# Forward pass of a hybrid transformer with a mixture-of-experts layer

A Trainium2 kernel in Tile, and a series of changes to it. Each change is traced through the code, then its result is given.

The kernel runs 256 tokens, held as two tiles of 128 rows, through mixers, feed-forward layers, eight routed experts and attention layers. Each fp32 weight half is fetched by `load`, split by ScalarE, VectorE and GpSimd into `whi` and `wlo` tiles, and multiplied on PE with three matmuls per k. `mm` calls `tick` after each half; `tick` runs the callbacks left with `later`, prepares the next half with `advance`, and moves a side generator such as `gather`. `phase` keeps PE in program order, and both calls of `experts` in `moe` also keep DVE, Activation and Pool in program order. Tokens beyond an expert's 128 places go through `overflow`, which reruns all experts inside a `tc.If` with its own weight tiles in `self.slow`.

## The inputs

The reference program's inputs, by name, type and shape:

~~~text
x: float32 [1, 256, 1024]
norm_mix: float32 [2, 1024]
w_in: float32 [2, 1024, 3336]
attn_f_bias: float32 [2, 8]
q_norm_gain: float32 [2, 64]
k_norm_gain: float32 [2, 64]
conv_w: float32 [2, 3, 256]
hgrn_lb_logits: float32 [2, 256]
mix_out_gain: float32 [2, 1024]
w_out: float32 [2, 1024, 1024]
norm_ffn: float32 [2, 1024]
ffn_w_gate: float32 [1, 1024, 3584]
ffn_w_up: float32 [1, 1024, 3584]
ffn_w_down: float32 [1, 3584, 1024]
moe_router_w: float32 [1, 1024, 8]
moe_router_b: float32 [1, 8]
moe_w_gate: float32 [1, 8, 1024, 3584]
moe_w_up: float32 [1, 8, 1024, 3584]
moe_w_down: float32 [1, 8, 3584, 1024]
ln1_g_2: float32 [2, 1024]
w_in_2: float32 [2, 1024, 6048]
a_q_norm_2: float32 [2, 64]
a_k_norm_2: float32 [2, 64]
b_lambda_2: float32 [2, 4, 32]
b_subln_2: float32 [2, 64]
c_q_norm_2: float32 [2, 384]
c_kv_norm_2: float32 [2, 256]
c_w_uq_2: float32 [2, 384, 768]
c_w_ukv_2: float32 [2, 256, 1024]
w_branch_2: float32 [2, 3, 512, 1024]
w_out_2: float32 [2, 1024, 1024]
ln2_g_2: float32 [2, 1024]
w_ff1_2: float32 [2, 1024, 4096]
w_ff2_2: float32 [2, 4096, 1024]
final_g_2: float32 [1024]
~~~

## The kernel

This version passes the check below. Parts that the changes do not touch are left out, as marked.

~~~python
import math
from contextlib import ExitStack, contextmanager, nullcontext
import numpy as np
import concourse.bacc as bacc
import concourse.bass as bass
import concourse.tile as tile
from concourse import mybir
from concourse.bass_utils import run_bass_kernel_spmd
F32 = mybir.dt.float32
F32R = mybir.dt.float32r
BF16 = mybir.dt.bfloat16
I32 = mybir.dt.int32
U8 = mybir.dt.uint8
AF = mybir.ActivationFunctionType
OP = mybir.AluOpType
AX = mybir.AxisListType
PSUM = bass.MemoryType.PSUM
DEPTH, SEQ, D, NT = 2, 256, 1024, 2
D_FF, D_FF_2, NE, CAP = 3584, 4096, 8, 128
EPS, TINY = 1e-6, 1e-30
P = 128
PE = mybir.EngineType.PE
BLOCK1_CHUNKS = [[(2312, 2568), (1536, 1544)], [(2568, 2824), (3080, 3336)], [(512, 1024)], [(0, 512)],
                 [(1024, 1536)], [(1544, 1800), (2056, 2312)], [(1800, 2056), (2824, 3080)]]
GQA_ORDER = [4 * kv + j for j in range(4) for kv in range(2)]
DIFF_ORDER = [2 * (4 * i + r) + c for i in range(2) for c in range(2) for r in range(4)]
# ... lines 27 to 31 left out
SUB, LEVELS, PRE = 0, 7, 8
def pack(w, chunks, nk, k_outer=False):
    units = []
    cols = [np.concatenate([w[:, a:b] for a, b in c], axis=1) if len(c) > 1 else w[:, c[0][0]:c[0][1]]
            for c in chunks]
    ng = w.shape[0] // (nk * P)
    order = ([(c, g) for g in range(ng) for c in range(len(cols))] if k_outer
             else [(c, g) for c in range(len(cols)) for g in range(ng)])
    for c, g in order:
        u = cols[c][g * nk * P:(g + 1) * nk * P].reshape(nk, P, -1).transpose(1, 0, 2)
        units.append(u.reshape(P, -1))
    return np.concatenate(units, axis=0)
def even(n, width):
    return [[(i, i + width)] for i in range(0, n, width)]
def columns(v):
    return np.ascontiguousarray(v.reshape(-1, P).T)
def angles(pos, dim, theta):
    frac = np.arange(0, dim, 2, dtype=np.float32) / np.float32(dim)
    inv = (np.float64(theta) ** -frac.astype(np.float64)).astype(np.float32)
    ang = (pos.astype(np.float32)[:, None] * inv[None, :]).astype(np.float64)
    return np.cos(ang).astype(np.float32), np.sin(ang).astype(np.float32)
# ... lines 53 to 79 left out
def layout(a):
# ... lines 81 to 118 left out
    for k, n in (("wmg", "moe_w_gate"), ("wmu", "moe_w_up"), ("wmd", "moe_w_down")):
        for e in range(NE):
            w = a[n][0, e]
            d[f"{k}{e}"] = pack(w, even(w.shape[1], 512), 4, k == "wmd")
    d["x"] = np.ascontiguousarray(a["x"][0])
    return d
RAW, PARTS = 4, 5
KN = {"na": 3, "nm": 3, "sk": 1, "pb": 1, "fa": 4, "g0": 3, "n0": 3, "n1": 3, "gr": 0.3, "fw": 1, "u1": 0, "u2": 1, "u34": (1, 0),"em": 1, "eh": 3, "sc": 1, "h": 2, "pm": 0.5, "pa": 0.5, "pe": 0.25, "pf": 0, "dc": 5, "fin": 4, "qk": 5, "ya": 4, "rH": 1.6, "dH": 1, "rF": 0.75, "dF": 2, "low": 5, "axk": 7, "axq": 7, "qb": 5, "qc": 4, "kc": 3, "dB": 3, "dC": 3, "mT": 2, "y2": 3, "yd": 5, "rA": 0.63, "rB": 0.95, "rC": 0.48}
OTHERS = {mybir.EngineType.DVE, mybir.EngineType.Activation, mybir.EngineType.Pool}
class Emitter:
    def __init__(self, ctx, tc, dram):
        self.ctx, self.tc, self.nc, self.A = ctx, tc, tc.nc, dram
        pool = lambda name, **k: ctx.enter_context(tc.tile_pool(name=name, bufs=1, **k))
        self.cp, self.xp = pool("const"), pool("xpool")
        self.wp, self.sm = pool("weights"), pool("small")
        self.plan, self.parts_of, self.on_pool, self.hold, self.skip = [], {}, False, False, 0
        self.spare, self.slow, self.pending, self.ready, self.side, self.rate, self.credit = [], None, [], {}, None, 0.0, 0.0
        self.ps, self.rows = pool("psum", space=PSUM), pool("rows")
        self.started, self.gain, self.following = None, None, ()
        self.setup()
    lb, oml, first = (), (), []
    def setup(self):
        nc, cp, A = self.nc, self.cp, self.A
        self.x = []
        for t in range(NT):
            x = self.xp.tile([P, D], F32, name=f"x{t}")
            nc.sync.dma_start(x, A["x"][t * P:(t + 1) * P, :])
            self.x.append(x)
        self.col = cp.tile([P, A["p_col"].shape[1]], F32, name="col")
        nc.scalar.dma_start(self.col, A["p_col"])
        self.ident = cp.tile([P, P], F32, name="ident")
        sq = cp.tile([P, 4, P], F32, name="sq")
# ... lines 151 to 154 left out
        self.prow = cp.tile([P, n], F32, name="row")
        def rest():
            nc.sync.dma_start(self.prow, A["p_row"].broadcast_to([P, n]))
            nc.sync.dma_start(sq, sq_in[:, 1:, :])
        self.identr = cp.tile([P, P], F32R, name="identr")
        nc.vector.tensor_copy(self.identr, self.ident)
        self.load_rest = rest
        self.nhalf = cp.tile([P, 16], F32, name="nhalf")
# ... lines 163 to 175 left out
    def phase(self, name, pieces=1, extra=0, probs=4, share=0.0):
        with self.tc.tile_pool(name=name, bufs=1, reuse_waits="tile") as pool, self.tc.manual_schedule(engines={PE}):
            self.pieces, self.extra, self.extra_pool, self.loads, self.probs = pieces, extra, pool, 0, probs
            self.pool_share, self.spare = share, []
            yield pool
    def unit(self, src, nk, n):
        raw = self.load(src, nk * n)
        return self.unit_parts(raw, nk, n, self.on_pool)
    def load(self, src, n):
# ... lines 185 to 188 left out
        elif i < RAW:
            raw = self.wp.tile([P, 1024], F32, name="raw", bufs=RAW)
        elif i < RAW + self.extra:
            raw = self.extra_pool.tile([P, 1024], F32, name="rawx", bufs=self.extra)
        else:
            raw = self.spare[i - RAW - self.extra]
        self.nc.sync.dma_start(raw[:, :n], src)
        return raw
    def unit_parts(self, raw, nk, n, on_pool=False):
        nc, wp = self.nc, self.wp
        if self.slow:
            hi, lo = (v[:, self.loads % 2, :] for v in self.slow[1:])
        else:
            hi, lo = (wp.tile([P, 1024], F32R, name=g, bufs=PARTS) for g in ("whi", "wlo"))
        size = nk * n
        cut = 0 if on_pool else int(size * (1 - self.pool_share)) // P * P
        for i, j in ((0, cut), (cut, size)) if self.pieces == 2 else ((0, size),):
            nc.scalar.activation(hi[:, i:j], raw[:, i:j], AF.Copy)
        for engine, i, j in ((nc.vector, 0, cut), (nc.gpsimd, cut, size)):
            if i < j:
                engine.tensor_sub(lo[:, i:j], raw[:, i:j], hi[:, i:j].bitcast(F32))
        return tuple(v[:, :nk * n].rearrange("p (k n) -> p k n", k=nk) for v in (hi, lo))
    def whalf(self, name, i, h, nk=4, n=512):
        if (name, i, h) in self.parts_of:
            return self.parts_of.pop((name, i, h))
        k = -(-nk // 2)
        a, b = ((0, k), (k, nk))[h]
        if (name, i, h) in self.ready:
            return self.unit_parts(self.ready.pop((name, i, h)), b - a, n, self.on_pool)
        return self.unit(self.A[name][i * P:(i + 1) * P, a * n:b * n], b - a, n)
    def follow(self, plan):
        self.plan, self.hold = list(plan)[::-1], False
        for i in range(PARTS - 1):
            self.advance()
    def advance(self, on_pool=False):
        if self.skip:
            self.skip -= 1
        elif self.plan:
            key = self.plan.pop()
            self.on_pool = on_pool
            self.parts_of[key] = self.whalf(*key)
            self.on_pool = False
    def wunit(self, name, i, nk=4, n=512):
        return [self.whalf(name, i, h, nk, n) for h in range(2)]
    def mm(self, out, X, k0, ts, W, first, last, c0=0, n=None):
        nc = self.nc
        xh, xl = X
        W = [(wh, wl, k) for wh, wl in W for k in range(wh.shape[1])]
        for i, (wh, wl, k) in enumerate(W):
            w = slice(c0, c0 + (wh.shape[2] if n is None else n))
            f, l = first and i == 0, last and i == len(W) - 1
            a, b = xh[:, k0 + i, ts], xl[:, k0 + i, ts]
            h, o = wh[:, k, w], wl[:, k, w]
            nc.tensor.matmul(out, a, h, start=f, stop=False)
            nc.tensor.matmul(out, a, o, start=False, stop=False)
            nc.tensor.matmul(out, b, h, start=False, stop=l)
            if k == wh.shape[1] - 1:
                self.tick()
    def psum(self, name, bufs):
        return self.ps.tile([P, 512], F32, name=name, bufs=bufs)
    def split(self, src, dh, dl, gain=None):
        nc = self.nc
        if gain is None:
            nc.scalar.activation(dh, src, AF.Copy)
            nc.vector.tensor_sub(dl, src, dh.bitcast(F32))
        else:
            nc.scalar.activation(dh, src, AF.Copy, scale=gain)
            nc.vector.scalar_tensor_tensor(dl, src, gain, dh.bitcast(F32), op0=OP.mult, op1=OP.subtract)
    def transpose_split(self, src, X, k0, ts, gain=None):
        nc = self.nc
        n = len(src)
        p = self.psum("tp", 2).rearrange("p (k n) -> p k n", k=4)
        for i, s in enumerate(src):
            nc.tensor.transpose(p[:, i, :], s, self.ident)
        if gain is None:
            self.split(p[:, :n, :], X[0][:, k0:k0 + n, ts], X[1][:, k0:k0 + n, ts])
        else:
            for i in range(n):
                self.split(p[:, i, :], X[0][:, k0 + i, ts], X[1][:, k0 + i, ts], gain[:, i:i + 1])
    def rstd(self, ss, n, width):
        nc, sm = self.nc, self.sm
        ms = sm.tile([P, 16], F32, name="ms", bufs=4)
        r = sm.tile([P, 16], F32, name="rs", bufs=4)
        nc.vector.tensor_scalar(ms[:, :n], ss, 1.0 / width, EPS, op0=OP.mult, op1=OP.add)
        nc.gpsimd.tensor_tensor(r[:, :n], ms[:, :n], self.nhalf[:, :n], op=OP.pow)
        return r[:, :n]
    def row(self, t, shape=(P, D), dt=F32):
        return self.rows.tile(list(shape), dt, name=f"row{t}", bufs=1)
    def gain_row(self, i):
        g = self.rows.tile([P, D], F32, name="gain", bufs=1)
        self.nc.scalar.dma_start(g, self.A["p_gain"][i:i + 1, :].broadcast_to([P, D]))
        return g
    def row_rms(self, src, dst, gain):
        nc, sm = self.nc, self.sm
        ss = sm.tile([P, 2], F32, name="ss2", bufs=2)
        ms = sm.tile([P, 2], F32, name="ms2", bufs=2)
# ... lines 285 to 292 left out
    def group_rms(self, src, g, pool, dst, dwidth=64):
        nc = self.nc
        n = g * dwidth
        sq = pool.tile([P, 512], F32, name="grpsq", bufs=1)[:, :n]
        sq = sq.rearrange("p (g d) -> p g d", g=g)
        ss = self.sm.tile([P, 16], F32, name="gss", bufs=2)[:, :g]
        nc.scalar.activation(sq, src, AF.Square)
        nc.vector.tensor_reduce(ss, sq, axis=AX.X, op=OP.add)
        r = self.rstd(ss, g, dwidth)
        nc.vector.tensor_tensor(dst, src, r.unsqueeze(2).to_broadcast([P, g, dwidth]), op=OP.mult)
    def xT(self, name="xT"):
        return tuple(self.xp.tile([P, 8, SEQ], F32R, name=name + s, bufs=1) for s in "hl")
    def norm_tile(self, t, X, gain):
        r = self.row_rms(self.x[t], self.row(t), gain)
        def out():
            for q in range(2):
                self.transpose_split([r[:, (4 * q + i) * P:(4 * q + i + 1) * P] for i in range(4)], X, 4 * q,
                                     self.tok(t))
        return r, out
    def fetch_gain(self):
        if self.following:
            self.gain = self.gain_row(self.following[0])
    def start_norm(self):
        if self.following and self.following[1]:
            X = self.xT()
            r, out = self.norm_tile(0, X, self.gain)
            self.later(out, KN["n0"])
            self.started = X, r
    def norm_T(self, i, after=3):
        if self.started:
            (X, r0), self.started = self.started, None
        else:
            if self.gain is None:
                self.gain = self.gain_row(i)
            X = self.xT()
            r0, out = self.norm_tile(0, X, self.gain)
            out()
        r1, out = self.norm_tile(1, X, self.gain)
        self.later(out, after)
        self.gain = None
        return X, [r0, r1]
    def tok(self, t):
        return slice(t * P, (t + 1) * P)
    def gemm(self, X, name, i, nk=4, n=512, groups=2, bank=("mm", 2)):
        W = [self.wunit(name, i * groups + g, nk, n) for g in range(groups)]
        for t in range(NT):
            p = self.psum(*bank)[:, :n]
            for g in range(groups):
                self.mm(p, X, g * nk, self.tok(t), W[g], g == 0, g == groups - 1)
            yield t, p
    def later(self, fn, after=1):
        if after == 0:
            return fn()
        self.pending.append([after, fn])
    def tick(self, all_of_them=False):
        ahead = not all_of_them and not self.hold
        if ahead and not KN["pb"]:
            self.advance()
        due = []
        for p in self.pending:
            p[0] -= 1
            if p[0] <= 0 or all_of_them:
                due.append(p)
        self.pending = [p for p in self.pending if p not in due]
        for p in due:
            p[1]()
        if ahead and KN["pb"]:
            self.advance()
        if not all_of_them:
            self.credit += self.rate
            while self.side and self.credit >= 1:
                self.credit -= 1
                self.step()
    def step(self):
        if next(self.side, self) is self:
            self.side = None
    def alongside(self, steps, rate, delay=0):
        self.side, self.rate, self.credit = steps, rate, -rate * delay
    def drain(self):
        while self.side:
            self.step()
    def add_out(self, acc, t, n):
        c = slice(n * 512, (n + 1) * 512)
        self.nc.vector.tensor_add(self.x[t][:, c], acc, self.x[t][:, c])
    def out_gemm(self, Y, name, parts=((0, 1), (2, 3)), last=True, before=None):
        if last:
            self.fetch_gain()
        for qs in parts:
            W = [[self.whalf(name, q // 2 * 2 + n, q % 2) for q in qs] for n in range(2)]
# ... lines 382 to 391 left out
    def ffn(self, X, pool, chunks, up_fn, down):
        acc = [[self.psum("acc", 4) for _ in range(2)] for _ in range(NT)]
        def do_down(c, H):
            W = [self.wunit(down, c * 2 + n) for n in range(2)]
            for t in range(NT):
                for n in range(2):
                    self.mm(acc[t][n], H, 0, self.tok(t), W[n], c == 0, c == chunks - 1)
                    if c == chunks - 1:
                        self.add_out(acc[t][n], t, n)
                if t == 0 and c == chunks - 1:
                    self.start_norm()
        self.fetch_gain()
        prev = None
        for c in range(chunks):
            H = tuple(pool.tile([P, 4, SEQ], F32R, name="hT" + s, bufs=2) for s in "hl")
            for t, h in up_fn(c):
                self.later(lambda t=t, h=h, H=H: self.transpose_split(
                    [h[:, i * P:(i + 1) * P] for i in range(4)], H, 0, self.tok(t)), KN["h"])
            if prev is not None:
                do_down(c - 1, prev)
            prev = H
        self.tick(True)
        do_down(chunks - 1, prev)
    def dense_ffn(self, l):
        nc = self.nc
        with self.phase(f"ffn{l}", extra=5, share=KN["pf"]) as pool:
            X, _ = self.norm_T(2 * l + 1)
            def up(c):
                G = []
                for t, p in self.gemm(X, "wfg", c):
                    g = pool.tile([P, 512], F32, name="silu", bufs=3)
                    nc.scalar.activation(g, p, AF.Silu)
                    G.append(g)
                for t, p in self.gemm(X, "wfu", c):
                    h = pool.tile([P, 512], F32, name="hid", bufs=2)
                    nc.vector.tensor_mul(h, p, G[t])
                    yield t, h
            self.ffn(X, pool, D_FF // 512, up, "wfd")
    def relu_ffn(self, l):
        nc = self.nc
        with self.phase(f"ff2{l}", extra=5, share=KN["pf"]) as pool:
            X, _ = self.norm_T(5 + 2 * l)
            def up(c):
                for t, p in self.gemm(X, f"w2f{l}", c):
                    r = pool.tile([P, 512], F32, name="relu", bufs=2)
                    h = pool.tile([P, 512], F32, name="hid", bufs=2)
                    nc.scalar.activation(r, p, AF.Relu)
                    nc.vector.tensor_mul(h, r, r)
                    yield t, h
            self.ffn(X, pool, D_FF_2 // 512, up, f"w2d{l}")
    def setup1(self, sp):
        nc, A, cp = self.nc, self.A, self.b1
        self.lb, self.oml = [], []
        self.seg = cp.tile([P, 9, P], F32R, name="seg")
        self.lvl = cp.tile([P, 7, P], U8, name="lvl")
        self.negb = cp.tile([P, P], BF16, name="negb")
        self.identb = cp.tile([P, P], BF16, name="identb")
        nc.vector.tensor_copy(self.identb, self.ident)
        z = sp.tile([P, 2, 256], F32, name="lbraw", tag="tree", bufs=2)
        nc.sync.dma_start(z, A["p_lb"].broadcast_to([P, 512]).rearrange("p (k n) -> p k n", k=2))
        m = sp.tile([P, 256], F32, name="lbmax", tag="tree", bufs=2)
# ... lines 453 to 456 left out
        r = sp.tile([P, 256], F32, name="lbrec", tag="At", bufs=2)
        nc.vector.reciprocal(r, m)
        nc.vector.tensor_tensor(z, z, r.unsqueeze(1).to_broadcast([P, 2, 256]), op=OP.mult)
        for l in range(DEPTH):
            lb = cp.tile([P, 256], F32, name=f"lb{l}")
# ... lines 462 to 466 left out
            oml = cp.tile([P, 256], F32, name=f"oml{l}")
# ... lines 468 to 470 left out
        seg = sp.tile([P, 9, P], F32, name="segraw", tag="qT", bufs=1)
        nc.sync.dma_start(seg, A["c_seg"].rearrange("p (k n) -> p k n", k=9))
        nc.gpsimd.tensor_copy(self.seg, seg)
        lvl = sp.tile([P, 7, P], F32, name="lvlraw", tag="kT", bufs=1)
        nc.sync.dma_start(lvl, A["c_lvl"].rearrange("p (k n) -> p k n", k=7))
        nc.gpsimd.tensor_copy(self.lvl, lvl)
        neg = sp.tile([P, P], F32, name="negraw", tag="tok", bufs=3)
# ... lines 478 to 480 left out
        for l in range(DEPTH):
            g = cp.tile([P, 1], F32, name=f"gq{l}")
            nc.vector.tensor_mul(g, self.g_q[l], self.qscale)
            self.gq.append(g)
    def mixer1(self, l):
        nc, ps, sm = self.nc, self.ps, self.sm
        with self.phase(f"mix{l}", pieces=2, probs=3, share=KN["pm"]) as pool:
            tl = lambda name, shape, dt=F32, bufs=1, tag=None: pool.tile(shape, dt, name=name, tag=tag or name, bufs=bufs)
            X, _ = self.norm_T(2 * l, KN["nm"])
            lfh, lfl, rk, rq, rv, dc, av, sz, sn, sf = ({} for _ in range(10))
            name = f"w1b{l}"
            szg = self.rows.tile([P, NT, 512], F32, name="gain", bufs=1)
# ... lines 493 to 507 left out
            for t, p in self.gemm(X, f"w1a{l}", 0, n=264):
                sf[t] = sm.tile([P, 8], F32, name=f"sf{t}")
# ... lines 510 to 530 left out
            def decay_sums():
                p = self.psum("acc", 4)[:, :8 * NT].rearrange("p (t h) -> p t h", t=NT)
                for t in range(NT):
                    nc.tensor.matmul(p[:, t, :], self.tri, ls[:, t, :], start=True, stop=t == 0)
                    if t == 1:
                        nc.tensor.matmul(p[:, t, :], self.ones, ls[:, 0, :], start=False, stop=True)
                d = sm.tile([P, NT, 8], F32, name="dc")
                nc.vector.tensor_copy(d, p)
                for t in range(NT):
                    dc[t] = d[:, t, :]
# ... lines 541 to 547 left out
            Y = self.xT("yT")
            kT, qT = tl("kT", [66, 8, SEQ]), tl("qT", [66, 8, SEQ])
            def finish(y, k0, scale=None):
                g = y.rearrange("p t g d -> p (t g) d")
                self.group_rms(g, 8, pool, g)
# ... lines 553 to 560 left out
            def hgrn():
                yield from self.hgrn(l, pool, lfh, lfl, rk, rq, rv, y_r)
                finish(y_r, 6, rg)
# ... lines 564 to 605 left out
                    def before(t):
                        if t == 0:
                            scope.enter_context(self.tc.manual_schedule(engines=OTHERS))
                        else:
                            self.first_weights()
# ... lines 611 to 613 left out
    def log_sigmoid(self, sf):
        nc, sm = self.nc, self.sm
        a, b = (sm.tile([P, NT, 8], F32, name=n) for n in ("lsa", "lsb"))
# ... lines 617 to 624 left out
    def softmax_rows(self, L, nh, S, pool, sums, name="prob", scale=1.0):
        nc, sm = self.nc, self.sm
        L = L[:, :nh * S].rearrange("p (h s) -> p h s", h=nh)
        nm = sm.tile([P, 4], F32, name="nm", bufs=3)[:, :nh]
# ... lines 629 to 631 left out
        pr = pool.tile([P, 512], F32, name=name, bufs=self.probs)[:, :nh * S].rearrange("p (h s) -> p h s", h=nh)
# ... lines 633 to 636 left out
    def probs_T(self, blocks, pool, k):
# ... lines 638 to 642 left out
        pT = pool.tile([P, 4, P], F32, name="probT", bufs=2)
# ... lines 644 to 648 left out
    def fox(self, l, pool, qT, kT, av, Y):
# ... lines 650 to 652 left out
        for k in range(len(steps) + 2):
# ... lines 654 to 673 left out
            if k < len(steps):
                t, h0 = steps[k]
                S, nh = (t + 1) * P, 4 // (t + 1)
                if h0 == 0:
                    sums[t] = sm.tile([P, 8], F32, name="sums", bufs=2)
                L = self.psum("acc", 4)
# ... lines 680 to 688 left out
    def hgrn(self, l, pool, lfh, lfl, rk, rq, rv, y_r):
        nc = self.nc
        qk, R, At, Ax = {}, {}, {}, {}
        for c in range(2):
# ... lines 693 to 697 left out
            qk[c] = pool.tile([P, 4, P], F32, name="qkT", bufs=2)
            nc.scalar.activation(qk[c], tp, AF.Copy)
            for t in range(NT):
                E = R[c, t] = pool.tile([P, 8, P], F32, name="tree", bufs=2) if c else self.row(t, (P, 8, P))
# ... lines 702 to 716 left out
        for c in range(2):
            At[c] = pool.tile([P, 4, P], F32, name="At", bufs=2)
            Ax[c] = pool.tile([P, 2, P], F32, name="Ax", bufs=2)
# ... lines 720 to 753 left out
    def moe(self, l):
        nc, sm, A = self.nc, self.sm, self.A
        with self.phase("moe", extra=8, share=KN["pe"]) as pool:
            spare = self.ahead.tile([P, 4, D], F32, name="spare", tag="qT", bufs=1)
            self.spare = [spare[:, i, :] for i in range(4)]
            strib, onesb = (pool.tile([P, P], BF16, name=n) for n in ("strib", "onesb"))
# ... lines 760 to 763 left out
            most, most_i = (pool.tile([P, 1], t, name=n) for n, t in (("most", F32), ("mosti", I32)))
            lg, gates = (pool.tile([P, NT, NE], F32, name=n) for n in ("lg", "gates"))
            mask = pool.tile([P, NT, NE], BF16, name="mask")
            small = lambda name, shape: pool.tile(shape, F32, name=name, bufs=2)
            def route():
                w = pool.tile([P, 8, 2, NE], F32R, name="wrouter")
                self.split(self.w_router, w[:, :, 0, :], w[:, :, 1, :])
                for t in range(NT):
# ... lines 772 to 795 left out
                    H[t] = tuple(pool.tile([P, D], F32R, name=f"h{t}{s}") for s in "hl")
# ... lines 797 to 801 left out
                for t in range(NT):
# ... lines 803 to 806 left out
                    pos[t] = pool.tile([P, NE], F32, name=f"pos{t}")
# ... lines 808 to 811 left out
            def weigh():
# ... lines 813 to 815 left out
                nc.vector.reciprocal(s, s)
                nc.vector.tensor_tensor(gates, gates, s.unsqueeze(2).to_broadcast([P, NT, NE]), op=OP.mult)
                for t in range(NT):
                    gate[t] = gates[:, t]
                p = self.psum("tp", 2)[:, :NE]
                for t in range(NT):
                    nc.tensor.matmul(p, onesb, mask[:, t], start=t == 0, stop=t == 1)
                nc.vector.tensor_reduce(most, p, axis=AX.X, op=OP.max)
            with self.tc.manual_schedule(engines=OTHERS):
                if not self.plan:
                    self.follow(self.expert_plan())
                    self.hold = True
                self.experts(pool, H, gate, pos, range(2), X, route, weigh)
                nc.vector.tensor_copy(most_i, most)
                self.fetch_ahead(KN["fa"])
            n = nc.values_load(most_i[0:1, 0:1], min_val=0, max_val=SEQ)
            with self.tc.If(n > CAP):
                self.overflow(pool, H, gate, pos)
            self.fetch_gain()
            with self.tc.manual_schedule(engines=OTHERS):
                self.skip = KN["sk"]
                self.experts(pool, H, gate, pos, range(2, NE))
    def overflow(self, pool, H, gate, pos):
        nc = self.nc
        later = [pool.tile([P, NE], F32, name=f"later{t}") for t in range(NT)]
        for t in range(NT):
            nc.vector.tensor_scalar(later[t], pos[t], float(-CAP), None, op0=OP.add)
        kept = self.plan, self.parts_of, self.ready, self.loads
        self.plan, self.parts_of, self.ready = [], {}, {}
        parts = self.xT("xT")
        self.slow = (self.rows.tile([P, D], F32, name="gain", bufs=1),
                     *(v.rearrange("p k n -> p (k n)").rearrange("p (a n) -> p a n", a=2) for v in parts))
        self.experts(pool, H, gate, later, range(NE))
        self.slow = None
        self.plan, self.parts_of, self.ready, self.loads = kept
    def fetch_ahead(self, n):
        for key in self.plan[::-1][:n]:
            name, i, h = key
            self.ready[key] = self.load(self.A[name][i * P:(i + 1) * P, h * 1024:(h + 1) * 1024], 1024)
    def expert_plan(self):
        chunks = D_FF // 512
        chunk = lambda e, k, u: [(f"wm{k}{e}", 2 * u + i, h) for i in range(2) for h in range(2)]
        return [x for e in range(NE) for c in range(chunks + 1)
                for x in ((chunk(e, "g", c) + chunk(e, "u", c) if c < chunks else [])
                          + (chunk(e, "d", c - 1) if c else []))] + self.first
    def first_weights(self):
        self.plan, self.hold = self.expert_plan()[::-1], True
        self.advance()
        for i in range(PARTS - 2):
            self.later(self.advance, KN["fw"] + i)
    def experts(self, pool, H, gate, pos, span, dense=None, route=None, weigh=None):
        nc = self.nc
        chunks = D_FF // 512
        X, ohT, gs, one_hot = {}, {}, {}, {}
        def gather(e):
            x = X[e] = X[e + 1] = self.xT("xT" if e % 4 and not self.slow else "yT")
            oh = one_hot[e] = [pool.tile([P, SEQ], F32R, name=f"oh{t}", bufs=2) for t in range(NT)]
            for t in range(NT):
                for i in range(2):
                    nc.vector.tensor_scalar(oh[t][:, i * P:(i + 1) * P], self.iota, pos[t][:, e + i:e + i + 1],
                                            None, op0=OP.is_equal)
            yield
            for f in range(0, 8, 2):
                p = self.psum(*(("acc", 4) if dense and e == 0 and f % 4 else ("tp", 2))).rearrange(
                    "p (k n) -> p k n", k=2)
                for k in range(2):
                    for t in range(NT):
                        for s in range(2):
                            nc.tensor.matmul(p[:, k, :], H[t][s][:, (f + k) * P:(f + k + 1) * P], oh[t],
                                             start=t == 0 and s == 0, stop=t == 1 and s == 1)
                self.split(p, x[0][:, f:f + 2, :], x[1][:, f:f + 2, :])
                yield
            for i in range(2):
                o = ohT[e + i] = pool.tile([P, NT, P], F32R, name="ohT", bufs=3)
                p = self.psum("tp", 2)
                for t in range(NT):
                    nc.tensor.transpose(p[:, t * P:(t + 1) * P], oh[t][:, i * P:(i + 1) * P].bitcast(F32), self.ident)
                nc.vector.tensor_copy(o, p[:, :SEQ].rearrange("p (t n) -> p t n", t=2))
                g = gs[e + i] = pool.tile([P, 1], F32, name="gs", bufs=3)
                p = self.psum("tp", 2)[:, :NE]
                for t in range(NT):
                    nc.tensor.matmul(p, oh[t][:, i * P:(i + 1) * P].bitcast(F32), gate[t], start=t == 0, stop=t == 1)
                nc.vector.tensor_copy(g, p[:, e + i:e + i + 1])
                yield
        def scatter(e, ye, t, n, i=None):
            p = self.psum("mm", 2)
            for s in range(2):
                nc.tensor.matmul(p, ohT[e][:, t, :], ye[s][:, n if i is None else i, :], start=s == 0, stop=s == 1)
            self.add_out(p, t, n)
        def dense_gate():
            hs = []
            def keep(t, p):
                if t == 0:
                    weigh()
                    hs.extend(self.row(s, (P, NT, 512), F32R) for s in range(2))
                self.split(p, hs[0][:, t, :], hs[1][:, t, :])
            for t, p in self.gemm(dense, "wmg0", 0):
                if t == 0:
                    self.later(lambda p=p: keep(0, p), 4)
            keep(1, p)
            for i in range(3):
                self.step()
                if i < 2:
                    self.advance(KN["u34"][i])
            self.hold, self.rate = False, KN["gr"]
            p = self.psum("mm", 2)
            for t in range(NT):
                for s in range(2):
                    nc.tensor.matmul(p, one_hot[0][t][:, :P], hs[s][:, t, :], start=t == 0 and s == 0,
                                     stop=t == 1 and s == 1)
            return p
        def routed():
            yield from route()
            yield from gather(0)
        if dense:
            self.alongside(routed(), 1)
        else:
            self.alongside(gather(span[0]), 1)
            for _ in range(KN["g0"]):
                self.step()
        for e in span:
            if self.slow and e and e % 2 == 0:
                self.alongside(gather(e), 1)
                self.drain()
            ts = self.tok(e % 2)
            acc = [self.psum("acc", 4) for _ in range(2)]
            def down(c, Hc, n):
                self.mm(acc[n], Hc, 0, slice(0, P), self.wunit(f"wmd{e}", c * 2 + n), c == 0, c == chunks - 1)
            prev = None
            for c in range(chunks):
                if c == 2 and e % 2 and e != span[-1] and not self.slow:
                    self.alongside(gather(e + 1), 0.3)
                if dense and e == 0 and c == 0:
                    pg = dense_gate()
                else:
                    pg = self.psum("mm", 2)
                    for g in range(2):
                        self.mm(pg, X[e], 4 * g, ts, self.wunit(f"wmg{e}", 2 * c + g), g == 0, g == 1)
                sg = pool.tile([P, 512], F32, name="esilu", bufs=2)
                nc.scalar.activation(sg, pg, AF.Silu)
                pu = self.psum("mm", 2)
                for g in range(2):
                    self.mm(pu, X[e], 4 * g, ts, self.wunit(f"wmu{e}", 2 * c + g), g == 0, g == 1)
                h = pool.tile([P, 512], F32, name="ehid", bufs=2)
                Hc = tuple(pool.tile([P, 4, P], F32R, name="ehT" + s, bufs=2) for s in "hl")
                self.later(lambda h=h, pu=pu, sg=sg: nc.vector.tensor_mul(h, pu, sg), KN["em"])
                self.later(lambda h=h, Hc=Hc: self.transpose_split(
                    [h[:, k * P:(k + 1) * P] for k in range(4)], Hc, 0, slice(0, P)), KN["eh"])
                if prev is not None:
                    for n in range(2):
                        down(c - 1, prev, n)
                prev = Hc
            self.drain()
            self.tick(True)
            if e == NE - 1:
                self.later(lambda: setattr(self, "skip", 1), 4)
                for n in range(2):
                    down(chunks - 1, prev, n)
                    if n == 1:
                        self.advance(True)
                    ye = tuple(pool.tile([P, 1, 512], F32R, name="yl" + s, tag=s, bufs=2) for s in ("esilu", "ehid"))
                    self.split(acc[n], ye[0][:, 0, :], ye[1][:, 0, :], gs[e])
                    for t in range(NT):
                        if n == 0:
                            self.later(lambda ye=ye, t=t: scatter(e, ye, t, 0, 0))
                        else:
                            scatter(e, ye, t, 1, 0)
                            if t == 0 and not self.slow:
                                self.start_norm()
                                self.advance(True)
                continue
            for n in range(2):
                down(chunks - 1, prev, n)
            ye = tuple(self.row(s, (P, NT, 512), F32R) for s in range(2))
            for n in range(2):
                self.split(acc[n], ye[0][:, n, :], ye[1][:, n, :], gs[e])
            for t in range(NT):
                for n in range(2):
                    self.later(lambda e=e, ye=ye, t=t, n=n: scatter(e, ye, t, n), KN["sc"] + 2 * t + n)
        self.tick(True)
    def setup2(self, stack):
        nc = self.nc
        cp = stack.enter_context(self.tc.tile_pool(name="const2", bufs=1, reuse_waits="tile"))
        rope = cp.tile([P, NT, 208], F32, name="rope")
        for t in range(NT):
            nc.gpsimd.dma_start(rope[:, t, :], self.A["c_rope"][t * P:(t + 1) * P, :])
        self.rope_a, self.rope_b, self.rope_c = rope[:, :, 0:128], rope[:, :, 128:144], rope[:, :, 144:208]
    def params2(self, l, cp):
        nc = self.nc
        o = 24 + l * 256
        tab = cp.tile([P, NT, 4, 64], F32, name="tab")
# ... lines 1007 to 1013 left out
        pr = cp.tile([P, 2, 32], F32, name="lamp")
        sl = cp.tile([P, 2], F32, name="lams")
# ... lines 1016 to 1018 left out
        nlam = cp.tile([P, 1], F32, name="nlam")
# ... lines 1020 to 1022 left out
        gs = cp.tile([P, 1], F32, name="gsub")
        nc.vector.tensor_scalar(gs, self.g_sub[l], 1.0 - init, None, op0=OP.mult)
        return tab, nlam, gs
    def rotate(self, dst, src, tab, m, w, pool):
        nc = self.nc
        bc = lambda a: a.unsqueeze(1).to_broadcast([P, m, 2 * w])
        x = pool.tile([P, 128], F32, name="rot", bufs=2)[:, :2 * m * w].rearrange("p (m w) -> p m w", m=m)
        nc.vector.tensor_tensor(x, src, bc(tab[:, 2 * w:4 * w]), op=OP.mult)
        nc.vector.tensor_tensor(dst, src, bc(tab[:, 0:2 * w]), op=OP.mult)
        nc.vector.tensor_add(dst[:, :, 0:w], dst[:, :, 0:w], x[:, :, w:2 * w])
        nc.vector.tensor_add(dst[:, :, w:2 * w], dst[:, :, w:2 * w], x[:, :, 0:w])
    def axial(self, src, g, tabs, pool):
        nc = self.nc
        n = pool.tile([P, 8, 64], F32, name="axn", tag="tok", bufs=3)[:, :g, :]
        self.group_rms(src.rearrange("p (h d) -> p h d", h=g), g, pool, n)
        m = pool.tile([P, 512], F32, name="axm", tag="grpsq", bufs=1)[:, :64 * g].rearrange("p (h d) -> p h d", h=g)
# ... lines 1039 to 1045 left out
        return n
    def heads_T(self, dst, blocks, t, scale=None, rows=P):
        nc = self.nc
        for g in range(0, len(blocks), 4):
# ... lines 1050 to 1058 left out
    def parts(self, n, stationary, pool):
        nc = self.nc
        s = pool.tile([P, 8, 3, 32], F32R, name="parts", tag="gate", bufs=3)
        hi, lo = (s[:, :, 0:2, :], s[:, :, 2, :]) if stationary else (s[:, :, 0:3:2, :], s[:, :, 1, :])
        scale = 32 ** -0.5 if stationary else 1.0
        nc.scalar.activation(hi, n.unsqueeze(2).to_broadcast([P, 8, 2, 32]), AF.Copy, scale=scale)
        nc.vector.scalar_tensor_tensor(lo, n, scale, s[:, :, 0, :].bitcast(F32), op0=OP.mult, op1=OP.subtract)
        return s
    def parts_T(self, dst, s, g0, t):
        nc = self.nc
        for g in (0, 4):
            tp = self.psum("tp", 2).rearrange("p (k n) -> p k n", k=4)
            for i in range(4):
                nc.tensor.transpose(tp[:96, i, :].bitcast(F32R), s[:, g + i].rearrange("p a d -> p (a d)"), self.identr)
            if g:
                nc.scalar.activation(dst[:, g0 + g:g0 + g + 4, self.tok(t)], tp[:96], AF.Copy)
            else:
                nc.vector.tensor_copy(dst[:, g0 + g:g0 + g + 4, self.tok(t)], tp[:96])
    def flat(self, a, lo, hi):
        return a[:, lo:hi, :].rearrange("p a b -> p (a b)")
    def mixer2(self, l):
        nc, sm = self.nc, self.sm
        with self.phase(f"att{l}", pieces=2, share=KN["pa"]) as pool:
            tl = lambda name, shape, dt=F32, bufs=1, tag=None: (
                self.ahead if (tag or name) == "qT" else pool).tile(shape, dt, name=name, tag=tag or name, bufs=bufs)
            with self.tc.manual_schedule(engines=OTHERS) if self.parts_of else nullcontext():
                X, _ = self.norm_T(4 + 2 * l, KN["na"])
                tab, nlam, gsub = self.params2(l, pool)
            wa, wb = f"w2a{l}", f"w2b{l}"
            Y = self.xT("yT")
# ... lines 1089 to 1113 left out
            def values():
                v = self.rows.tile([P, NT, 8, 64], F32, name="gain", bufs=1)
                return [v[:, t] for t in range(NT)]
# ... lines 1117 to 1134 left out
            def merge(n, c, src, k0):
                cs = slice(c * 512, (c + 1) * 512)
                G = []
# ... lines 1138 to 1141 left out
                W = self.wunit(f"w2br{l}", c * 3 + n)
# ... lines 1143 to 1167 left out
            W = self.wunit(f"w2kv{l}", 0, 2, 1024)
# ... lines 1169 to 1186 left out
            M = self.xT("yT")
            def merged_T(t, q):
                tp = self.psum("tp", 2).rearrange("p (k n) -> p k n", k=4)
                for i in range(4):
                    nc.tensor.transpose(tp[:, i, :], merged[:, t, (4 * q + i) * P:(4 * q + i + 1) * P], self.ident)
                self.split(tp, M[0][:, 4 * q:4 * q + 4, self.tok(t)], M[1][:, 4 * q:4 * q + 4, self.tok(t)], 0.5)
# ... lines 1193 to 1197 left out
    def low_rms(self, src, width, pool):
        n = pool.tile([P, 512], F32, name="lown", tag="tok", bufs=3)[:, :width]
        ss = self.sm.tile([P, 1], F32, name="ss", bufs=2)
        self.nc.scalar.activation(n, src, AF.Square, accum_out=ss)
        r = self.rstd(ss, 1, width)
        self.nc.vector.tensor_scalar(n, src, r, None, op0=OP.mult)
        return n
    def logits(self, q, k, t):
        L = self.psum("acc", 4)
        for i in range(2):
            o = L[:, i * SEQ:(i + 1) * SEQ]
            pairs = ([(q[i][0], k[i][0]), (q[i][0], k[i][1]), (q[i][1], k[i][0])] if isinstance(q[i], tuple)
                     else [(q[i], k[i])])
            for n, (a, b) in enumerate(pairs):
                self.nc.tensor.matmul(o, a[:, self.tok(t)], b, start=n == 0, stop=n == len(pairs) - 1)
        return L
    def attend(self, pool, pairs, Y, k0):
# ... lines 1215 to 1217 left out
        for k in range(NT * n + 2):
# ... lines 1219 to 1233 left out
            if k < NT * n:
                t, j = divmod(k, n)
                if j == 0:
                    sums[t] = sm.tile([P, 8], F32, name="sums", bufs=2)
                pair = pairs[j]
                L = self.logits([a[0] for a in pair], [a[1] for a in pair], t)
# ... lines 1240 to 1242 left out
    def over_sums(self, o, sums, pool):
        nc = self.nc
        r = self.sm.tile([P, 8], F32, name="rsum", bufs=2)
        nc.vector.reciprocal(r, sums)
        y = pool.tile([P, 8, 64], F32, name="yh", tag="tok", bufs=3)
        nc.vector.tensor_tensor(y, o, r.unsqueeze(2).to_broadcast([P, 8, 64]), op=OP.mult)
        return y
    def attend_diff(self, nlam, gsub, pool, qT, kT, v, Y, k0):
        nc, sm = self.nc, self.sm
        probs, o, sums = {}, {}, {}
        for k in range(NT * 8 + 4):
# ... lines 1254 to 1268 left out
            if k < NT * 8:
# ... lines 1270 to 1272 left out
                if h == 0:
                    sums[t] = sm.tile([P, 8, 2], F32, name="dsums", bufs=2)
                L = self.logits([qT[:, a, :] for a in m], [kT[:, a, :] for a in m], t)
                pr = self.softmax_rows(L, 2, SEQ, pool, sums[t][:, h, :])
                c = sm.tile([P, 2], F32, name="dcoef", bufs=3)
# ... lines 1278 to 1281 left out
            yield
    def diff_T(self, y, Y, k0, t, gain):
        tp = self.psum("tp", 2).rearrange("p (k n) -> p k n", k=4)
        for i in range(4):
            self.nc.tensor.transpose(tp[:, i, :], self.flat(y, 2 * i, 2 * i + 2), self.ident)
        self.split(tp, Y[0][:, k0:k0 + 4, self.tok(t)], Y[1][:, k0:k0 + 4, self.tok(t)], gain)
    def final(self, out):
        g = self.gain or self.gain_row(8)
        for t in range(NT):
            self.nc.sync.dma_start(out[t * P:(t + 1) * P, :], self.row_rms(self.x[t], self.row(t), g))
STAGES = [("mix", 0), ("ffn", 0), ("mix", 1), ("moe", 1), ("att", 0), ("ff2", 0), ("att", 1), ("ff2", 1), ("fin", 0)]
def emit(tc, dram, out, stages=STAGES):
    with ExitStack() as ctx:
# ... lines 1295 to 1301 left out
        with ExitStack() as scope:
            if stages[0][0] in ("mix", "ffn"):
                e.b1 = scope.enter_context(tc.tile_pool(name="const1", bufs=1, reuse_waits="tile"))
# ... lines 1305 to 1311 left out
        with ExitStack() as scope:
            e.ahead = scope.enter_context(tc.tile_pool(name="ahead", bufs=1, reuse_waits="tile"))
# ... lines 1314 to 1329 left out
def kernel(**inputs):
# ... lines 1331 to 1333 left out
    dram = {k: nc.dram_tensor(f"in_{k}_dram", v.shape, mybir.dt.from_np(v.dtype), kind="ExternalInput").ap()
            for k, v in arrays.items()}
    out = nc.dram_tensor("out_0_dram", (SEQ, D), F32, kind="ExternalOutput").ap()
# ... lines 1337 to 1342 left out
~~~

## The check

Each version is built for the chip and then run in the instruction-level simulator with its race detector on. The run must end, and the outputs must be finite and agree with the reference within bounds. A version can fail by a data race (a PSUM bank conflict among them), a semaphore race, a deadlock, NaN or inf, wrong values, a read of memory that it has not written, or a refusal by the build. The simulator fills memory that was never written with NaN and refuses most reads of bytes that still belong to an earlier tile. Tile gives a tile its slot at its first write; tiles of one tag take their slots in the order in which the code first writes them, while other ready work may be reordered; a deadlock over slots is found when the kernel is built.

## Change 1, to the kernel above

~~~diff
--- before.py
+++ after.py
@@ -123,7 +123,7 @@
     d["x"] = np.ascontiguousarray(a["x"][0])
     return d
 RAW, PARTS = 4, 5
-KN = {"na": 3, "nm": 3, "sk": 1, "pb": 1, "fa": 4, "g0": 3, "n0": 3, "n1": 3, "gr": 0.3, "fw": 1, "u1": 0, "u2": 1, "u34": (1, 0),"em": 1, "eh": 3, "sc": 1, "h": 2, "pm": 0.5, "pa": 0.5, "pe": 0.25, "pf": 0, "dc": 5, "fin": 4, "qk": 5, "ya": 4, "rH": 1.6, "dH": 1, "rF": 0.75, "dF": 2, "low": 5, "axk": 7, "axq": 7, "qb": 5, "qc": 4, "kc": 3, "dB": 3, "dC": 3, "mT": 2, "y2": 3, "yd": 5, "rA": 0.63, "rB": 0.95, "rC": 0.48}
+KN = {"gn": 1, "na": 3, "nm": 3, "sk": 1, "pb": 1, "fa": 10, "g0": 3, "n0": 3, "n1": 3, "gr": 0.3, "fw": 1, "u1": 0, "u2": 1, "u34": (1, 0),"em": 1, "eh": 3, "sc": 1, "h": 2, "pm": 0.5, "pa": 0.5, "pe": 0.25, "pf": 0, "dc": 5, "fin": 4, "qk": 5, "ya": 4, "rH": 1.6, "dH": 1, "rF": 0.75, "dF": 2, "low": 5, "axk": 7, "axq": 7, "qb": 5, "qc": 4, "kc": 3, "dB": 3, "dC": 3, "mT": 2, "y2": 3, "yd": 5, "rA": 0.63, "rB": 0.95, "rC": 0.48}
 OTHERS = {mybir.EngineType.DVE, mybir.EngineType.Activation, mybir.EngineType.Pool}
 class Emitter:
     def __init__(self, ctx, tc, dram):
@@ -197,7 +197,7 @@
     def unit_parts(self, raw, nk, n, on_pool=False):
         nc, wp = self.nc, self.wp
         if self.slow:
-            hi, lo = (v[:, self.loads % 2, :] for v in self.slow[1:])
+            hi, lo = self.slow[1:]
         else:
             hi, lo = (wp.tile([P, 1024], F32R, name=g, bufs=PARTS) for g in ("whi", "wlo"))
         size = nk * n
@@ -229,21 +229,23 @@
             self.parts_of[key] = self.whalf(*key)
             self.on_pool = False
     def wunit(self, name, i, nk=4, n=512):
-        return [self.whalf(name, i, h, nk, n) for h in range(2)]
+        half = lambda h: self.whalf(name, i, h, nk, n)
+        return [lambda h=h: half(h) for h in range(2)] if self.slow else [half(h) for h in range(2)]
     def mm(self, out, X, k0, ts, W, first, last, c0=0, n=None):
         nc = self.nc
         xh, xl = X
-        W = [(wh, wl, k) for wh, wl in W for k in range(wh.shape[1])]
-        for i, (wh, wl, k) in enumerate(W):
-            w = slice(c0, c0 + (wh.shape[2] if n is None else n))
-            f, l = first and i == 0, last and i == len(W) - 1
-            a, b = xh[:, k0 + i, ts], xl[:, k0 + i, ts]
-            h, o = wh[:, k, w], wl[:, k, w]
-            nc.tensor.matmul(out, a, h, start=f, stop=False)
-            nc.tensor.matmul(out, a, o, start=False, stop=False)
-            nc.tensor.matmul(out, b, h, start=False, stop=l)
-            if k == wh.shape[1] - 1:
-                self.tick()
+        for j, w in enumerate(W):
+            wh, wl = w() if callable(w) else w
+            for k in range(wh.shape[1]):
+                c = slice(c0, c0 + (wh.shape[2] if n is None else n))
+                f, l = first and j + k == 0, last and j == len(W) - 1 and k == wh.shape[1] - 1
+                a, b = xh[:, k0, ts], xl[:, k0, ts]
+                h, o = wh[:, k, c], wl[:, k, c]
+                nc.tensor.matmul(out, a, h, start=f, stop=False)
+                nc.tensor.matmul(out, a, o, start=False, stop=False)
+                nc.tensor.matmul(out, b, h, start=False, stop=l)
+                k0 += 1
+            self.tick()
     def psum(self, name, bufs):
         return self.ps.tile([P, 512], F32, name=name, bufs=bufs)
     def split(self, src, dh, dl, gain=None):
@@ -821,12 +823,12 @@
                 for t in range(NT):
                     nc.tensor.matmul(p, onesb, mask[:, t], start=t == 0, stop=t == 1)
                 nc.vector.tensor_reduce(most, p, axis=AX.X, op=OP.max)
+                nc.vector.tensor_copy(most_i, most)
             with self.tc.manual_schedule(engines=OTHERS):
                 if not self.plan:
                     self.follow(self.expert_plan())
                     self.hold = True
                 self.experts(pool, H, gate, pos, range(2), X, route, weigh)
-                nc.vector.tensor_copy(most_i, most)
                 self.fetch_ahead(KN["fa"])
             n = nc.values_load(most_i[0:1, 0:1], min_val=0, max_val=SEQ)
             with self.tc.If(n > CAP):
@@ -842,9 +844,7 @@
             nc.vector.tensor_scalar(later[t], pos[t], float(-CAP), None, op0=OP.add)
         kept = self.plan, self.parts_of, self.ready, self.loads
         self.plan, self.parts_of, self.ready = [], {}, {}
-        parts = self.xT("xT")
-        self.slow = (self.rows.tile([P, D], F32, name="gain", bufs=1),
-                     *(v.rearrange("p k n -> p (k n)").rearrange("p (a n) -> p a n", a=2) for v in parts))
+        self.slow = self.rows.tile([P, D], F32, name="gain", bufs=1), self.row(0, dt=F32R), self.row(1, dt=F32R)
         self.experts(pool, H, gate, later, range(NE))
         self.slow = None
         self.plan, self.parts_of, self.ready, self.loads = kept
@@ -868,7 +868,7 @@
         chunks = D_FF // 512
         X, ohT, gs, one_hot = {}, {}, {}, {}
         def gather(e):
-            x = X[e] = X[e + 1] = self.xT("xT" if e % 4 and not self.slow else "yT")
+            x = X[e] = X[e + 1] = self.xT("yT")
             oh = one_hot[e] = [pool.tile([P, SEQ], F32R, name=f"oh{t}", bufs=2) for t in range(NT)]
             for t in range(NT):
                 for i in range(2):
@@ -918,6 +918,9 @@
                 if i < 2:
                     self.advance(KN["u34"][i])
             self.hold, self.rate = False, KN["gr"]
+            for s in "hl":
+                x = self.xp.tile([P, 2, D], F32, name="xT" + s, bufs=1)
+                self.spare += [x[:, i, :] for i in range(2)]
             p = self.psum("mm", 2)
             for t in range(NT):
                 for s in range(2):
@@ -943,8 +946,6 @@
                 self.mm(acc[n], Hc, 0, slice(0, P), self.wunit(f"wmd{e}", c * 2 + n), c == 0, c == chunks - 1)
             prev = None
             for c in range(chunks):
-                if c == 2 and e % 2 and e != span[-1] and not self.slow:
-                    self.alongside(gather(e + 1), 0.3)
                 if dense and e == 0 and c == 0:
                     pg = dense_gate()
                 else:
@@ -961,6 +962,8 @@
                 self.later(lambda h=h, pu=pu, sg=sg: nc.vector.tensor_mul(h, pu, sg), KN["em"])
                 self.later(lambda h=h, Hc=Hc: self.transpose_split(
                     [h[:, k * P:(k + 1) * P] for k in range(4)], Hc, 0, slice(0, P)), KN["eh"])
+                if c == chunks - 1 and e % 2 and e != span[-1] and not self.slow:
+                    self.alongside(gather(e + 1), KN["gn"])
                 if prev is not None:
                     for n in range(2):
                         down(c - 1, prev, n)
~~~

The change makes `wunit` lazy under `self.slow`, moves the overflow parts to `row0` and `row1`, gathers only into `yT`, and lends `xTh` and `xTl` to `self.spare`. Two things are to be checked: whether `row0` and `row1` stay with `self.slow` throughout `overflow`, and whether the `xTh` and `xTl` slots have no other live tile while `load` writes into them.

`overflow` now sets `self.slow` to a `gain` tile, `self.row(0, dt=F32R)` and `self.row(1, dt=F32R)`; `row` gives each tag `bufs=1`. `unit_parts` rewrites these two for every half, so their last readers are matmuls of expert 7. Slow expert 0 ends with `ye = tuple(self.row(s, (P, NT, 512), F32R) for s in range(2))`, and `split` must write `ye[0]` into `row0`.

That write waits for expert 7's matmuls. The scatters of expert 0 read `ye` and are emitted in ticks one to four of expert 1. PE keeps program order, so the matmuls of experts 2 to 7 stand behind them. One slot has two owners, each waiting for the other. DVE is not held to program order there: gathers 2 and 4 fill both slots of `oh0` and `oh1`, their PE readers are stuck, and gather 6 finds no slot.

For `xT`, `one_hot[0]` is read right after the lending and exists only once `route` has ended, and the dense `gemm` precedes it. `start_norm`'s `X` is written in the closing `tick(True)`. That place holds; the build deadlocks over `row0`.

Verdict: it deadlocks.

Result: the version deadlocked.

~~~text
DeadlockException: Deadlock detected!
Tile oh0_13675 (needed by I-13677, InstTensorScalarPtr from kernel.py::875) is waiting for a slot of tag 'oh0' (without tag= or offset=, a tile's tag is its name) of pool 'moe' (bufs=2); all of that tag's slots are held by oh0_11665, oh0_9655.
Tile oh1_13676 (needed by I-13679, InstTensorScalarPtr from kernel.py::875) is waiting for a slot of tag 'oh1' (without tag= or offset=, a tile's tag is its name) of pool 'moe' (bufs=2); all of that tag's slots are held by oh1_11666, oh1_9656.
Tile row0_8678 (needed by I-8680, InstActivation from kernel.py::257) is waiting for a slot of tag 'row0' (without tag= or offset=, a tile's tag is its name) of pool 'rows' (bufs=1); all of that tag's slots are held by row0_7657.
[cut]
~~~

## Change 2, to the kernel above

~~~diff
--- before.py
+++ after.py
@@ -229,21 +229,23 @@
             self.parts_of[key] = self.whalf(*key)
             self.on_pool = False
     def wunit(self, name, i, nk=4, n=512):
-        return [self.whalf(name, i, h, nk, n) for h in range(2)]
+        half = lambda h: self.whalf(name, i, h, nk, n)
+        return [lambda h=h: half(h) for h in range(2)] if self.slow else [half(h) for h in range(2)]
     def mm(self, out, X, k0, ts, W, first, last, c0=0, n=None):
         nc = self.nc
         xh, xl = X
-        W = [(wh, wl, k) for wh, wl in W for k in range(wh.shape[1])]
-        for i, (wh, wl, k) in enumerate(W):
-            w = slice(c0, c0 + (wh.shape[2] if n is None else n))
-            f, l = first and i == 0, last and i == len(W) - 1
-            a, b = xh[:, k0 + i, ts], xl[:, k0 + i, ts]
-            h, o = wh[:, k, w], wl[:, k, w]
-            nc.tensor.matmul(out, a, h, start=f, stop=False)
-            nc.tensor.matmul(out, a, o, start=False, stop=False)
-            nc.tensor.matmul(out, b, h, start=False, stop=l)
-            if k == wh.shape[1] - 1:
-                self.tick()
+        for j, w in enumerate(W):
+            wh, wl = w() if callable(w) else w
+            for k in range(wh.shape[1]):
+                c = slice(c0, c0 + (wh.shape[2] if n is None else n))
+                f, l = first and j + k == 0, last and j == len(W) - 1 and k == wh.shape[1] - 1
+                a, b = xh[:, k0, ts], xl[:, k0, ts]
+                h, o = wh[:, k, c], wl[:, k, c]
+                nc.tensor.matmul(out, a, h, start=f, stop=False)
+                nc.tensor.matmul(out, a, o, start=False, stop=False)
+                nc.tensor.matmul(out, b, h, start=False, stop=l)
+                k0 += 1
+            self.tick()
     def psum(self, name, bufs):
         return self.ps.tile([P, 512], F32, name=name, bufs=bufs)
     def split(self, src, dh, dl, gain=None):
~~~

The change makes `wunit` return callables while `self.slow` is set, and makes `mm` call each one just before its matmuls. Two things are to be checked: whether the flattened indices, `start` and `stop` flags and `tick` calls in `mm` match the old sequence, and whether each half picked by `self.loads % 2` keeps its weights until the matmuls on it have read them.

The old list numbered each pair of half and k with `i` and read `xh[:, k0 + i, ts]`. The new loops visit the same pairs in the same order, and `k0 += 1` follows each pair. `j + k == 0` holds for the first pair only, and the `stop` test for the last k of the last half only, so each group keeps one `start` and one `stop`. `self.tick()` stands after the inner loop, hence after the last k of each half, where the old test put it. Outside `self.slow`, `wunit` still returns a list of tuples, which are not callable, so that sequence is unchanged.

Under `self.slow`, `overflow` has emptied `plan`, `parts_of` and `ready`. Each `w()` therefore reaches `unit`, which fills one half. Its two k give six matmuls, emitted at once, and only afterwards does the next `w()` write. Whatever `self.loads % 2` selects, a write that reuses a half follows its six readers in program order, and Tile makes it wait for them. `tick` prepares no weights between them because `plan` is empty. Every wait points to earlier work, so both places hold.

Verdict: it passes the check.

Result: the version passed the check.

## Change 3, to the kernel above

~~~diff
--- before.py
+++ after.py
@@ -965,21 +965,23 @@
                     for n in range(2):
                         down(c - 1, prev, n)
                 prev = Hc
-            self.drain()
+            if self.slow or e == span[-1]:
+                self.drain()
             self.tick(True)
-            if e == NE - 1:
-                self.later(lambda: setattr(self, "skip", 1), 4)
+            if self.slow or e == NE - 1:
+                if not self.slow:
+                    self.later(lambda: setattr(self, "skip", 1), 4)
                 for n in range(2):
                     down(chunks - 1, prev, n)
-                    if n == 1:
+                    if n == 1 and not self.slow:
                         self.advance(True)
                     ye = tuple(pool.tile([P, 1, 512], F32R, name="yl" + s, tag=s, bufs=2) for s in ("esilu", "ehid"))
                     self.split(acc[n], ye[0][:, 0, :], ye[1][:, 0, :], gs[e])
                     for t in range(NT):
-                        if n == 0:
+                        if n == 0 and not self.slow:
                             self.later(lambda ye=ye, t=t: scatter(e, ye, t, 0, 0))
                         else:
-                            scatter(e, ye, t, 1, 0)
+                            scatter(e, ye, t, n, 0)
                             if t == 0 and not self.slow:
                                 self.start_norm()
                                 self.advance(True)
~~~

The change calls `drain` only under `self.slow` or for the last expert of a span, and sends every slow expert's output through `yl` tiles with immediate scatters. Two things are to be checked: whether `routed` and `gather` have emitted all their steps before the next expert uses `X`, `ohT` and `gs`, and whether the `esilu` and `ehid` slots are free when the slow `yl` tiles claim them.

`gather` needs seven steps. In the second call `gather(2)` gets three at once and four from the first `pg` at rate 1. Experts 3 and 5 start `gather(e + 1)` at `c == 2`; chunks 2 to 6 hold 12 ticks each, so 60 ticks at 0.3 allow at least 17 steps. In the first call `dense_gate` reads `one_hot[0]`, which `gather(0)` sets after `route` ends, so at most six steps remain; expert 0 then has 4 + 6 × 12 = 76 ticks at 0.3, which is 22 steps. Experts 1 and 7 are `span[-1]` and drain, as does every slow expert. The dropped `drain` calls had nothing left to emit.

`sg` is read by the product one tick after it is queued, and `h` by the transposes at the third tick. `down(c - 1, prev, n)` of the last chunk brings four ticks and `self.tick(True)` follows, so all readers of both tags precede the first `yl` write. The tiles for `n` 0 and 1 take two slots per tag. Slow scatters read them immediately, before the next expert's `sg`. `scatter(e, ye, t, n, 0)` reads row 0 and adds to columns `n`. Both places hold.

Verdict: it passes the check.

Result: the version passed the check.
